# A change to a kernel

A Trainium2 kernel in raw Bass. Each change is traced through the code before it is run; then its result is given, and at the end why.

## The inputs

From the reference program:

~~~python
D_MODEL = 1024
BATCH = 1
SEQ = 512
DEPTH = 2
PLE_DIM = 256
FOX_HEADS = 8
FOX_HEAD_DIM = 64
FOX_WIDTH = FOX_HEADS * FOX_HEAD_DIM
HG_HEADS = 4
HG_KEY_DIM = 128
HG_VAL_DIM = 128
HG_WIDTH = HG_HEADS * HG_VAL_DIM
MIX_WIDTH = FOX_WIDTH + HG_WIDTH
IN_COLS = 3 * FOX_WIDTH + FOX_HEADS + 4 * HG_WIDTH
QUERY_BLOCK = 128
HG_CHUNK = 32
PEER_HEADS = 8
PEER_N_KEYS = 128
PEER_N_EXPERTS = PEER_N_KEYS * PEER_N_KEYS
PEER_QUERY_DIM = 256
PEER_HALF_DIM = PEER_QUERY_DIM // 2
PEER_TOPK = 16
PEER_TOKEN_BLOCK = 128
DEEPNORM_ALPHA = (2 * DEPTH) ** 0.25
DEEPNORM_BETA = (8 * DEPTH) ** -0.25
LN_EPS = 1e-5
RMS_EPS = 1e-6
MASK_VALUE = -1e30
LB_FLOOR = 1e-30
kernel_name = 'hybrid_fox_hgrn2_peer_deepnorm'
_drawn_inputs = setup_inputs
def setup_inputs(seed: int = 0) -> dict:
    key = jax.random.key(seed)
    ks = jax.random.split(key, 24)
    def nrm(k, shape, std):
        return std * jax.random.normal(k, shape, jnp.float32)
    beta = DEEPNORM_BETA
    col_scale = jnp.concatenate([
        jnp.ones((2 * FOX_WIDTH,), jnp.float32),
        jnp.full((FOX_WIDTH,), beta, jnp.float32),
        jnp.ones((FOX_HEADS + 2 * HG_WIDTH,), jnp.float32),
        jnp.full((HG_WIDTH,), beta, jnp.float32),
        jnp.ones((HG_WIDTH,), jnp.float32)])
    return {
        'x': nrm(ks[0], (BATCH, SEQ, D_MODEL), 1.0),
        'p': nrm(ks[1], (DEPTH, BATCH, SEQ, PLE_DIM), 1.0),
        'emb_ln_g': 1.0 + nrm(ks[2], (D_MODEL,), 0.02),
        'emb_ln_b': nrm(ks[3], (D_MODEL,), 0.02),
        'w_in': nrm(ks[4], (DEPTH, D_MODEL, IN_COLS), D_MODEL ** -0.5) * col_scale,
        'fox_fb': 1.0 + nrm(ks[5], (DEPTH, FOX_HEADS), 0.5),
        'fox_norm_g': 1.0 + nrm(ks[6], (DEPTH, FOX_WIDTH), 0.02),
        'hg_lb_logits': nrm(ks[7], (DEPTH, HG_HEADS * HG_KEY_DIM), 0.5),
        'hg_norm_g': 1.0 + nrm(ks[8], (DEPTH, HG_WIDTH), 0.02),
        'w_out': nrm(ks[9], (DEPTH, MIX_WIDTH, D_MODEL), beta * MIX_WIDTH ** -0.5),
        'ln1_g': 1.0 + nrm(ks[10], (DEPTH, D_MODEL), 0.02),
        'ln1_b': nrm(ks[11], (DEPTH, D_MODEL), 0.02),
        'peer_wq': nrm(ks[12], (DEPTH, D_MODEL, PEER_HEADS * PEER_QUERY_DIM), D_MODEL ** -0.5),
        'peer_keys': nrm(ks[13], (DEPTH, PEER_HEADS, 2, PEER_N_KEYS, PEER_HALF_DIM), PEER_HALF_DIM ** -0.5),
        'peer_u': nrm(ks[14], (DEPTH, PEER_N_EXPERTS, D_MODEL), D_MODEL ** -0.5),
        'peer_v': nrm(ks[15], (DEPTH, PEER_N_EXPERTS, D_MODEL), beta * PEER_HEADS ** -0.5),
        'ple_gate_w': nrm(ks[16], (DEPTH, D_MODEL, D_MODEL), D_MODEL ** -0.5),
        'ple_w': nrm(ks[17], (DEPTH, PLE_DIM, D_MODEL), beta * PLE_DIM ** -0.5),
        'ln2_g': 1.0 + nrm(ks[18], (DEPTH, D_MODEL), 0.02),
        'ln2_b': nrm(ks[19], (DEPTH, D_MODEL), 0.02),
    }
def setup_inputs(seed=0):
    import zlib
    import numpy as np
    out = dict(_drawn_inputs(seed))
    spreads = {}
    factors = {'fox_norm_g': 5.213, 'hg_norm_g': 7.826}
    for name, (base, spread) in spreads.items():
        noise = np.random.default_rng([zlib.crc32(name.encode()), seed]).standard_normal(out[name].shape)
        drawn = base * np.exp(spread * noise) if base else spread * noise
        out[name] = __import__('jax').numpy.asarray(drawn.astype(out[name].dtype))
    for name, factor in factors.items():
        out[name] = (out[name] * factor).astype(out[name].dtype)
    return out
~~~

## The kernel

This version passes the check below. Parts that the changes do not touch are left out, as marked.

~~~python
from contextlib import ExitStack
import concourse.bass as bass
from concourse import mybir
P = 128
T = 512
D = 1024
NT = T // P
NC = D // P
FH, FD = 8, 64
FW = FH * FD
HH, HD = 4, 128
HW = HH * HD
IN_COLS = 3 * FW + FH + 4 * HW
PH, NK, TOPK = 8, 128, 16
NE = NK * NK
SLOTS = PH * TOPK
PLE = 256
BANKS = 8
PANEL = 512
KC = NC // 2
RING = 4
GROUP = 4
UPANELS = NK // GROUP
CHUNK = 4
TB = P // 4
BLOCKS = T // TB
PAIR = 2
LEVELS = 8
STAIR = [TOPK // (a + 1) for a in range(TOPK)]
CAND = sum(STAIR)
LN_EPS, RMS_EPS, LB_FLOOR, MASK = 1e-5, 1e-6, 1e-30, -1e30
LN_SPLIT = 2.0 ** 60
ALU = mybir.AluOpType
ACT = mybir.ActivationFunctionType
# ... lines 35 to 38 left out
AX_X = mybir.AxisListType.X
class Signal:
    def __init__(self, sem, per_layer, before=0):
        self.sem, self.per_layer, self.before, self.made = sem, per_layer, before, 0
def build(nc, x, pT, emb_g, emb_b, w_in, fox_fb, fox_g, lbl, hg_g, w_out, ln1_g, ln1_b,
          wq, keysT, u, v, gate_w, ple_w, ln2_g, ln2_b, consts, out):
    DEPTH = w_in.shape[0]
    ALPHA = (2 * DEPTH) ** 0.25
    SCALE = FD ** -0.5
    act_dram = nc.dram_tensor("act_scratch", (DEPTH, UPANELS, P, GROUP * T), F32).ap()
    gate_dram = nc.dram_tensor("gate_scratch", (DEPTH, BLOCKS, P, NK, TB), F32).ap()
    c0 = 3 * FW + FH
    MIXER_PANELS = [(w_in, c0 + HW), (w_in, c0), (w_in, 0), (w_in, FW), (w_in, 2 * FW),
                    (w_in, c0 + 2 * HW), (w_in, c0 + 3 * HW), (w_out, 0), (w_out, PANEL)] + \
                   [(wq, PANEL * j) for j in range(4)]
    GATE_PANELS = [(gate_w, 0), (gate_w, PANEL)]
    K_U = 1 + 2 * len(MIXER_PANELS)
    K_GATE = K_U + 2 * UPANELS
    K_PLE, K_V = K_GATE + 2 * len(GATE_PANELS), K_GATE + 2 * len(GATE_PANELS) + 1
    LOADS = K_V + 2 * UPANELS
    S_GATE = 2 + KC * (K_U - 1)
    SPLITS = S_GATE + KC * 2 * len(GATE_PANELS)
    with ExitStack() as ctx:
        def sb(name, shape, dt=F32):
            return ctx.enter_context(nc.sbuf_tensor(name, shape, dt))
        names = []
        def sig(name, per_layer, before=0):
            s = Signal(ctx.enter_context(nc.semaphore(name)), per_layer, before)
            names.append((name, s))
            return s
        ps = ctx.enter_context(nc.psum_tensor("ps", [P, BANKS, 512], F32))
        h = sb("h", [P, NT, D])
        hT_hi = sb("hT_hi", [P, NC, T], F32R)
# ... lines 72 to 74 left out
        ng = sb("ng", [P, 2, 512])
# ... lines 76 to 78 left out
        def half(name, n):
            return shared.enter_context(nc.sbuf_tensor(name, [P, n], F32R))
# ... lines 81 to 99 left out
        level_mask = cst[:, 384:384 + LEVELS * P]
# ... lines 101 to 103 left out
        def part(at, *shape):
            n = 1
            for s in shape:
                n *= s
            ap = arena[:, at:at + n]
            if len(shape) == 2:
                return ap.rearrange("p (a b) -> p a b", b=shape[1])
            if len(shape) == 3:
                return ap.rearrange("p (a b c) -> p a b c", b=shape[1], c=shape[2])
            return ap
# ... lines 114 to 116 left out
        QE = part(0, LEVELS - 1, T)
        KE = part(3584, LEVELS - 1, T)
        gt = [part(2048 * j, HH, T) for j in range(3)]
        hqT = part(7168, HH, T)
        kT = part(9216, HH, T)
# ... lines 122 to 126 left out
        mix = part(21504, NT, D)
# ... lines 128 to 148 left out
        AT = work[:, 0:2048].rearrange("p (a l n) -> p a l n", a=2, n=P)
# ... lines 150 to 152 left out
        rinv = sb("rinv", [P, 2])
        state = sb("state", [P, HH, HD])
        kdT = sb("kdT", [P, 2, P])
        eblast = sb("eblast", [P, HH * NT])
        ssq = sb("ssq", [P, 16])
        lb_in = sb("lb_in", [P, DEPTH, HH])
        lb_all = sb("lb_all", [P, DEPTH, HH])
        lb_t = sb("lb_t", [P, 2, HH])
        lb = sb("lb", [P, 2, HH])
# ... lines 162 to 179 left out
        gains_in = sig("gains_in", 32)
# ... lines 181 to 188 left out
        var_ready = sig("var_ready", 4, 1)
        root_ready = sig("root_ready", 4, 1)
        casts = sig("casts", 0, 2)
        dve_step = sig("dve_step", 271, 15)
        act_step = sig("act_step", 1)
        turned = sig("turned", 3 * NC)
        hT_hi_ready = sig("hT_hi_ready", 3 * NC)
# ... lines 196 to 215 left out
        NS = FH * NT
        scored = sig("scored", NS)
        nmax_ready = sig("nmax_ready", NS)
        probs_ready = sig("probs_ready", NS)
        probs_turned = sig("probs_turned", NS)
        probsT_ready = sig("probsT_ready", NS)
        pv_done = sig("pv_done", NS)
        fox_out = sig("fox_out", NS)
        lev_ready = sig("lev_ready", HH)
        lev_exp = sig("lev_exp", HH)
        lev_mul = sig("lev_mul", HH)
        a_done = sig("a_done", 2 * HH * NT)
        at_ready = sig("at_ready", 2 * HH * NT)
        o_done = sig("o_done", HH * NT)
        o_out = sig("o_out", HH * NT)
        kd_turned = sig("kd_turned", HH * (NT - 1))
        kdT_ready = sig("kdT_ready", HH * (NT - 1))
        u_done = sig("u_done", HH * (NT - 1))
        state_ready = sig("state_ready", HH * (NT - 1))
        mix_ready = sig("mix_ready", 2)
        pre1 = sig("pre1", 8)
        pq_act = sig("pq_act", 8)
# ... lines 238 to 247 left out
        SEGS = [0, 1, 3, 5, 7, 8]
        NG = T // CHUNK
# ... lines 250 to 273 left out
        def settle(eng, passed):
            eng.sem_inc(passed.sem, 1)
        class Program:
            def __init__(self, eng, layer):
                self.eng, self.layer = eng, layer
            def need(self, s, n):
                self.eng.wait_ge(s.sem, self.layer * s.per_layer + (s.before + n))
            def mark(self, ins, s, n=1):
                ins.then_inc(s.sem, n)
                s.made += n
                return s.made
            def link(self, ins, s):
                self.need(s, self.mark(ins, s))
        def product(pr, n):
            if n % 4 < 3:
                pr.need(products, n // 4 * 3 + n % 4 + 1)
            else:
                pr.need(ring_used, 2 + 2 * KC * (n // 4 + 1))
        G_T1 = 0
        G_PROJ = G_T1 + NC
        G_FOX = G_PROJ + 29
        G_HG = G_FOX + 3 * NS
        G_T2 = G_HG + 4 * HH * NT + 2 * HH * (NT - 1) - HH * NT
        G_OUT = G_T2 + NC
        G_T3 = G_OUT + 8
        G_Q = G_T3 + NC
        G_PLE = 0
        def bank(g):
            return ps[:, g % BANKS, :]
        def fox_group(kind, s):
            g = G_FOX
            for st in range(NS + 2):
                for k in range(3):
                    q = st - k
                    if 0 <= q < NS:
                        if (k, q) == (kind, s):
                            return g
                        g += 1
        def hg_group(kind, j):
            g = G_HG
            for jj in range(HH * NT):
                for k in (0, 1, 3, 2, 4):
                    if k >= 3 and jj % NT == NT - 1:
                        continue
                    if (k, jj) == (kind, j):
                        return g
                    g += 1
        @block.sync
# ... lines 322 to 347 left out
                def row(a):
                    return a[at].rearrange("l d -> (l d)").partition_broadcast(P)
# ... lines 350 to 387 left out
        def _(pe):
# ... lines 389 to 393 left out
            with pe.Fori(0, DEPTH) as layer:
                pr = Program(pe, layer)
                freed = []
                def take(g, release):
                    assert g == len(freed), (g, len(freed))
                    if g >= BANKS:
                        pr.need(*freed[g - BANKS])
                    freed.append(release)
                    return bank(g)
                def turn(src, g0, n):
                    for c in range(NC):
                        o = take(g0 + c, (hT_lo_ready, n * NC + c + 1))
                        for i in range(NT):
                            mm = nc.tensor.transpose(o[:, i * P:(i + 1) * P], src[:, i, c * P:(c + 1) * P], ident)
                        pr.mark(mm, turned)
                    pr.need(hT_lo_ready, (n + 1) * NC)
                used = [0]
                def next_chunk():
                    pr.need(ring_lo_ready, used[0] + 1)
                    at = (used[0] % RING) * PANEL
                    return [w[:, at:at + PANEL] for w in (ring_hi, ring_lo)]
                def matmul3(o, lhs, rhs, start, stop):
                    for n, (a, b_) in enumerate(((1, 0), (0, 1), (0, 0))):
                        mm = nc.tensor.matmul(o, lhs[a], rhs[b_], start=(start and n == 0), stop=(stop and n == 2))
                    return mm
# ... lines 419 to 455 left out
                for st in range(NS + 2):
# ... lines 457 to 474 left out
                    if 0 <= st - 2:
                        s = st - 2
                        hd, i = s // NT, s % NT
                        o = take(fox_group(2, s), (fox_out, s + 1))
                        pr.need(probsT_ready, s + 1)
                        for j in range(i + 1):
                            mm = nc.tensor.matmul(o[:, 0:FD], probsT[:, s % 2, j * P:(j + 1) * P],
                                                  fv[:, j, hd * FD:(hd + 1) * FD], start=(j == 0), stop=(j == i))
                        pr.mark(mm, pv_done)
                pr.need(hdec_ready, 1)
                pr.need(v_ready, 8)
                for j in range(HH * NT):
                    hd, i = j // NT, j % NT
                    toks = slice(i * P, (i + 1) * P)
                    if i == 0:
                        pr.need(lev_mul, hd + 1)
                    for half in range(2):
                        o = take(hg_group(half, j), (at_ready, 2 * j + half + 1))
                        for k in range(4):
                            lev = 4 * half + k
                            kk = kT[:, hd, toks] if lev == 0 else KE[:, lev - 1, toks]
                            qq = hqT[:, hd, toks] if lev == 0 else QE[:, lev - 1, toks]
                            mm = nc.tensor.matmul(o[:, k * P:(k + 1) * P], kk, qq, start=True, stop=True)
                        pr.mark(mm, a_done)
                    up = hd * (NT - 1) + i
                    if i < NT - 1:
                        o = take(hg_group(3, j), (kdT_ready, up + 1))
                        pr.mark(nc.tensor.transpose(o[:, 0:P], kd[:, hd, toks], ident), kd_turned)
                    o = take(hg_group(2, j), (o_out, j + 1))
                    vv = hi[:, i, hd * HD:(hd + 1) * HD]
                    if i > 0:
                        pr.need(state_ready, up)
                        nc.tensor.matmul(o[:, 0:HD], qe[:, hd, toks], state[:, hd, :], start=True, stop=False)
                    pr.need(at_ready, 2 * j + 2)
                    for lev in range(LEVELS):
                        mm = nc.tensor.matmul(o[:, 0:HD], AT[:, j % 2, lev, :], vv,
# ... lines 511 to 537 left out
                def first_products(q, r, g):
                    tile = q * (2 * GROUP) + (r * GROUP + g + 1)
                    pe.wait_ge(u_lo_ready.sem, layer * NK + tile)
                    pe.wait_ge(gelu_done.sem, layer * NK + tile)
                    for c in range(NC):
                        mm = matmul3(bank(g), [x_[:, g % 2, c, :] for x_ in (u_hi, u_lo)],
                                     [x_[:, c, :] for x_ in (hT_hi, hT_lo)], c == 0, c == NC - 1)
                    mm.then_inc(a_full.sem, 1)
                def turn_table(i):
                    pr.need(table_ready, i + 1)
                    if i > 0:
                        pr.need(tab_ready, i)
                    for k in range(3):
                        mm = nc.tensor.transpose(bank(4)[:, k * P:(k + 1) * P], table[:, k, :], ident)
                    pr.mark(mm, table_turned)
# ... lines 553 to 593 left out
                def second_products(q, r, start=False, stop=False):
                    for g in range(GROUP):
                        tile = layer * NK + q * (2 * GROUP) + (r * GROUP + g + 1)
                        pe.wait_ge(v_lo_ready.sem, tile + v_lo_ready.before)
                        pe.wait_ge(w_lo_ready.sem, tile)
                        for k in range(BANKS):
                            i, half = k // 2, k % 2
                            mm = matmul3(bank(k), [x_[:, g, i * P:(i + 1) * P] for x_ in (w_hi, w_lo)],
                                         [x_[:, g, half * 512:(half + 1) * 512] for x_ in (v_hi, v_lo)],
                                         start and g == 0, stop and g == GROUP - 1)
                        mm.then_inc(y_done.sem, 1)
# ... lines 605 to 613 left out
        def _(act):
# ... lines 615 to 619 left out
            act.wait_ge(lb_shift.sem, 1)
            nc.scalar.activation(lb_in[:], lb_in[:], ACT.Exp).then_inc(lb_exp.sem, 1)
            act.wait_ge(var_ready.sem, 1)
            nc.scalar.activation(rstd[:], rstd[:], ACT.Sqrt).then_inc(root_ready.sem, 1)
            with act.Fori(0, DEPTH) as layer:
                pr = Program(act, layer)
                def turn(g0, n):
                    for c in range(NC):
                        pr.need(turned, n * NC + c + 1)
                        pr.mark(nc.scalar.copy(hT_hi[:, c, :], bank(g0 + c)), hT_hi_ready)
                def root(n, var):
                    pr.need(var_ready, n)
                    pr.mark(nc.scalar.activation(var, var, ACT.Sqrt), root_ready)
# ... lines 633 to 657 left out
                for i in range(NT):
                    product(pr, 24 + i)
                    pr.mark(nc.scalar.activation(silu[:, i, :], bank(G_PROJ + 25 + i), ACT.Sigmoid), hg_sig)
                for s in range(NS):
                    n = (s % NT + 1) * P
                    pr.need(nmax_ready, s + 1)
                    if s >= 2:
                        pr.need(probs_turned, s - 1)
                        pr.need(fox_out, s - 1)
                    pr.mark(nc.scalar.activation(probs[:, s % 2, 0:n], bank(fox_group(0, s))[:, 0:n], ACT.Exp,
                                                 scale=SCALE, bias=nmax[:, s % 2:s % 2 + 1],
                                                 accum_out=psum_p[:, s % 2:s % 2 + 1]), probs_ready)
                root(1, ssq[:, 0:NT])
                for hd in range(HH):
                    pr.need(lev_ready, hd + 1)
                    pr.mark(nc.scalar.activation(KE, KE, ACT.Exp), lev_exp)
                    for i in range(NT - 1):
                        up = hd * (NT - 1) + i
                        pr.need(kd_turned, up + 1)
                        if up >= 2:
                            pr.need(u_done, up - 1)
                        pr.mark(nc.scalar.copy(kdT[:, up % 2, :], bank(hg_group(3, hd * NT + i))[:, 0:P]), kdT_ready)
                root(2, ssq[:])
                turn(G_T2, 1)
                root(3, rstd[:])
                turn(G_T3, 2)
                for g in range(0, 16, 2):
                    product(pr, 36 + g)
                    pr.mark(nc.scalar.copy(pqT[:, g, :], bank(G_Q + g)), pq_act)
                for g in range(4 * NT):
                    pr.need(key_scored, g + 1)
                    pr.mark(nc.scalar.copy(scores_all[:, g // 4, (g % 4) * 512:(g % 4 + 1) * 512], bank(g)), score_sb)
                def split_u(q, r, g):
                    tile = q * (2 * GROUP) + (r * GROUP + g)
                    slot = (K_U + g // PAIR) % 2
                    if g % PAIR == 0:
                        act.wait_ge(panel_in[slot].sem, layer * panel_in[slot].per_layer +
                                    (q * 32 + 16 * r + 16 * ((K_U + g // PAIR) // 2 + 1)))
                    nc.scalar.copy(u_hi[:, g % 2].rearrange("p c n -> p (c n)"),
                                   panel[:, slot, g % PAIR * D:(g % PAIR + 1) * D]).then_inc(u_hi_ready.sem, 1)
                def activations(q, r, g, ahead=True):
                    tile = q * (2 * GROUP) + (r * GROUP + g + 1)
                    act.wait_ge(a_full.sem, layer * NK + tile)
# ... lines 701 to 716 left out
                def table_by_token(i):
                    pr.need(table_turned, i + 1)
                    pr.mark(nc.scalar.copy(tabT[:, 0:3, i * P:(i + 1) * P],
                                           bank(4)[:, 0:3 * P].rearrange("p (k t) -> p k t", k=3)), tab_ready)
                def exponentials(i):
                    pr.need(sel_shift, i + 1)
                    pr.mark(nc.scalar.activation(gate_e[:], gate_e[:], ACT.Exp), sel_exp)
# ... lines 724 to 757 left out
                def fetch(n, r):
                    act.dma_start(wact[:, r].rearrange("p g t -> p (g t)"),
                                  act_dram[bass.ds(layer, 1), bass.ds(n, 1)].rearrange("l n p c -> p (l n c)")
                                  ).then_inc(act_in[r].sem, 16)
                    act.dma_start(gin[:, r].rearrange("p j g t -> p j (g t)"),
                                  gate_dram[bass.ds(layer, 1), :, :, bass.ds(n * GROUP, GROUP), :]
                                  .rearrange("l j p g t -> p (l j) (g t)")).then_inc(gate_in[r].sem, 16)
# ... lines 765 to 771 left out
                def split_v(q, r):
                    for g in range(GROUP):
                        slot = (K_V + g // PAIR) % 2
                        if g % PAIR == 0:
                            act.wait_ge(panel_in[slot].sem, layer * panel_in[slot].per_layer +
                                        (q * 32 + 16 * r + 16 * ((K_V + g // PAIR) // 2 + 1)))
                        act.wait_ge(y_done.sem, layer * NK + q * (2 * GROUP) + (r * GROUP + g + 1))
                        nc.scalar.copy(v_hi[:, g], panel[:, slot, g % PAIR * D:(g % PAIR + 1) * D]
                                       ).then_inc(v_hi_ready.sem, 1)
                        if g == 0:
                            act.wait_ge(w_ready.sem, layer * UPANELS + q * 2 + (r + 1))
                        nc.scalar.copy(w_hi[:, g], wact[:, r, g]).then_inc(w_hi_ready.sem, 1)
                with act.Fori(0, UPANELS // 2 - 1) as q:
                    for r in range(2):
# ... lines 786 to 792 left out
        def _(pool):
# ... lines 794 to 796 left out
            with pool.Fori(0, DEPTH) as layer:
                pr = Program(pool, layer)
                def split(src, n, e):
                    at = slice(e % RING * PANEL, e % RING * PANEL + PANEL)
                    pool.wait_ge(ring_used.sem, layer * SPLITS + n)
                    nc.gpsimd.tensor_tensor(ring_hi[:, at], src, zeros, ALU.subtract).then_inc(ring_hi_ready.sem, 1)
                    pool.wait_ge(ring_hi_ready.sem, layer * SPLITS + n)
                    nc.gpsimd.tensor_tensor(ring_lo[:, at], src, ring_hi[:, at].bitcast(F32),
                                            ALU.subtract).then_inc(ring_lo_ready.sem, 1)
                def split_panels(first, end, k0, n0):
                    with pool.Fori(first, end) as j:
                        for r in range(2):
                            slot = panel_in[(k0 + r) % 2]
                            pool.wait_ge(slot.sem, layer * slot.per_layer + j * 16 + 16 * ((k0 + r) // 2 + 1))
                            settle(pool, pool_passed)
                            for c in range(KC):
                                split(panel[:, (k0 + r) % 2, c * PANEL:(c + 1) * PANEL],
                                      j * (2 * KC) + (n0 + r * KC + c + 1), n0 + r * KC + c)
# ... lines 815 to 817 left out
                for e in range(2):
                    split(panel[:, 0, e * PANEL:(e + 1) * PANEL], e + 1, e)
                split_panels(0, 7, 1, 2)
                pr.need(turned, 2 * NC)
                settle(pool, pool_passed)
                split_panels(7, len(MIXER_PANELS), 1, 2)
                def low_parts(k0, hi_ready, lo_ready, ring, hi_, lo_):
                    with pool.Fori(0, UPANELS // 2) as q:
                        for r in range(2):
                            for g in range(GROUP):
                                raw = panel[:, (k0 + g // PAIR) % 2, g % PAIR * D:(g % PAIR + 1) * D]
                                pool.wait_ge(hi_ready.sem, layer * NK + q * (2 * GROUP) + (r * GROUP + g + 1))
                                at = slice(g % ring * D, (g % ring + 1) * D)
                                nc.gpsimd.tensor_tensor(lo_[:, at], raw, hi_[:, at].bitcast(F32), ALU.subtract
                                                        ).then_inc(lo_ready.sem, 1)
# ... lines 833 to 836 left out
        def _(dve):
            before = [0]
            def first(ins):
                ins.then_inc(dve_step.sem, 1)
                before[0] += 1
                dve.wait_ge(dve_step.sem, before[0])
            def norm(src, step, root, signal):
                for i in range(NT):
                    for k in range(2):
# ... lines 846 to 884 left out
            dve.wait_ge(emb_in.sem, 32)
            def root0(ins):
                ins.then_inc(var_ready.sem, 1)
                dve.wait_ge(root_ready.sem, 1)
            norm(h, first, root0, lambda ins: ins.then_inc(h_ready.sem, 1))
            assert before[0] == dve_step.before, before[0]
            dve.wait_ge(const_in.sem, 16)
            nc.vector.tensor_copy(ident_b, ident).then_inc(casts.sem, 1)
            nc.vector.tensor_copy(cmask_b, cmask).then_inc(casts.sem, 1)
            with dve.Fori(0, DEPTH) as layer:
                pr = Program(dve, layer)
                def step(ins):
                    n = pr.mark(ins, dve_step)
                    pr.need(dve_step, n)
                    settle(dve, dve_passed)
                def root(ins):
                    pr.need(root_ready, pr.mark(ins, var_ready))
                def turn(g0, n):
                    for c in range(NC):
                        pr.need(hT_hi_ready, n * NC + c + 1)
                        pr.mark(nc.vector.tensor_tensor(hT_lo[:, c, :], bank(g0 + c), hT_hi[:, c, :].bitcast(F32),
                                                        ALU.subtract), hT_lo_ready)
# ... lines 907 to 960 left out
                for st in range(NS + 2):
# ... lines 962 to 979 left out
                    if 0 <= st - 2:
# ... lines 981 to 983 left out
                        if s >= 1:
                            pr.need(fox_out, s)
                        step(nc.vector.reciprocal(rinv[:, 0:1], psum_p[:, s % 2:s % 2 + 1]))
                        pr.need(pv_done, s + 1)
                        pr.mark(nc.vector.tensor_scalar(mix[:, i, hd * FD:(hd + 1) * FD],
                                                        bank(fox_group(2, s))[:, 0:FD], rinv[:, 0:1], None, ALU.mult),
                                fox_out)
                sq = gt[0]
                pr.need(pv_done, NS)
                pr.need(fox_out, NS)
                step(nc.vector.tensor_tensor(sq, mix[:, :, 0:FW], mix[:, :, 0:FW], ALU.mult))
                step(nc.vector.tensor_reduce(ssq[:, 0:NT], sq, AX_X, ALU.add))
                root(nc.vector.tensor_scalar(ssq[:, 0:NT], ssq[:, 0:NT], 1.0 / FW, RMS_EPS, ALU.mult, ALU.add))
                step(nc.vector.reciprocal(ssq[:, 0:NT], ssq[:, 0:NT]))
                pr.need(gains_in, 32)
                for i in range(NT):
                    last = nc.vector.scalar_tensor_tensor(out=mix[:, i, 0:FW], in0=mix[:, i, 0:FW],
                                                          scalar=ssq[:, i:i + 1], in1=ng[:, 0, :],
                                                          op0=ALU.mult, op1=ALU.mult)
                pr.mark(last, mix_ready)
                for hd in range(HH):
                    if hd > 0:
                        pr.need(a_done, 2 * NT * hd)
                    for lev in range(1, LEVELS):
                        m = 2 ** (lev - 1)
                        bb = b[:, hd, :].rearrange("p (g a m) -> p g a m", a=2, m=m)
                        dd = KE[:, lev - 1, :].rearrange("p (g a m) -> p g a m", a=2, m=m)
                        mid = bb[:, :, 0, m - 1:m].to_broadcast([P, T // (2 * m), m])
                        nc.vector.tensor_tensor(dd[:, :, 0, :], mid, bb[:, :, 0, :], ALU.subtract)
                        last = nc.vector.tensor_tensor(dd[:, :, 1, :], bb[:, :, 1, :], mid, ALU.subtract)
                    pr.mark(last, lev_ready)
                    pr.need(lev_exp, hd + 1)
                    def over_levels(ap):
                        return ap.rearrange("p (o t) -> p o t", o=1).to_broadcast([P, LEVELS - 1, T])
                    step(nc.vector.tensor_tensor(QE, KE, over_levels(hqT[:, hd, :]), ALU.mult))
                    pr.mark(nc.vector.tensor_tensor(KE, KE, over_levels(kT[:, hd, :]), ALU.mult), lev_mul)
                    for i in range(NT):
                        j = hd * NT + i
                        if j >= 2:
                            pr.need(o_done, j - 1)
                        for half in range(2):
                            pr.need(a_done, 2 * j + half + 1)
                            pr.mark(nc.vector.tensor_tensor(
                                AT[:, j % 2, 4 * half:4 * half + 4, :].rearrange("p l n -> p (l n)"),
                                bank(hg_group(half, j)), level_mask[:, half * 512:(half + 1) * 512], ALU.mult),
                                at_ready)
                        pr.need(o_done, j + 1)
                        pr.mark(nc.vector.tensor_copy(mix[:, i, FW + hd * HD:FW + (hd + 1) * HD],
                                                      bank(hg_group(2, j))[:, 0:HD]), o_out)
                        if i < NT - 1:
                            up = hd * (NT - 1) + i
                            pr.need(u_done, up + 1)
                            upd = bank(hg_group(4, j))[:, 0:HD]
                            if i == 0:
                                ins = nc.vector.tensor_copy(state[:, hd, :], upd)
                            else:
                                pr.need(state_ready, up)
                                ins = nc.vector.scalar_tensor_tensor(out=state[:, hd, :], in0=state[:, hd, :],
                                                                     scalar=eblast[:, j:j + 1], in1=upd,
                                                                     op0=ALU.mult, op1=ALU.add)
                            pr.mark(ins, state_ready)
                pr.need(o_out, HH * NT)
                pr.need(mix_ready, 1)
                o_hg = mix[:, :, FW:2 * FW]
                step(nc.vector.tensor_tensor(sq, o_hg, o_hg, ALU.mult))
                step(nc.vector.tensor_reduce(ssq[:], sq.rearrange("p i (h n) -> p (i h) n", n=HD), AX_X, ALU.add))
                root(nc.vector.tensor_scalar(ssq[:], ssq[:], 1.0 / HD, RMS_EPS, ALU.mult, ALU.add))
                step(nc.vector.reciprocal(ssq[:], ssq[:]))
                for i in range(NT):
                    for hd in range(HH):
                        cols = slice(FW + hd * HD, FW + (hd + 1) * HD)
                        last = nc.vector.scalar_tensor_tensor(
                            out=mix[:, i, cols], in0=mix[:, i, cols], scalar=ssq[:, i * HH + hd:i * HH + hd + 1],
                            in1=ng[:, 1, hd * HD:(hd + 1) * HD], op0=ALU.mult, op1=ALU.mult)
                step(last)
                pr.mark(nc.vector.tensor_tensor(o_hg, o_hg, silu, ALU.mult), mix_ready)
# ... lines 1060 to 1074 left out
                with dve.Fori(0, NT) as i:
                    tile = layer * NT + i
                    TILE_STEPS = 43
                    at_entry = dve_step.made
                    count = [0]
                    def tstep(ins):
                        ins.then_inc(dve_step.sem, 1)
                        count[0] += 1
                        dve.wait_ge(dve_step.sem, layer * dve_step.per_layer + i * TILE_STEPS +
                                    (dve_step.before + at_entry + count[0]))
                        settle(dve, dve_passed)
# ... lines 1086 to 1143 left out
                    nc.vector.tensor_tensor(gate, gate_e[:], gsum[:, 1, :].rearrange("p (h o) -> p h o", o=1)
                                            .to_broadcast([P, PH, TOPK]), ALU.mult).then_inc(table_ready.sem, 1)
                    dve.wait_ge(table_ready.sem, tile + 1)
                    settle(dve, dve_passed)
# ... lines 1148 to 1177 left out
                def weights(q, r):
                    dve.wait_ge(act_in[r].sem, layer * act_in[r].per_layer + (q * 16 + 16))
                    dve.wait_ge(gate_in[r].sem, layer * gate_in[r].per_layer + (q * 16 + 16))
                    ww = wact[:, r].rearrange("p g (j t) -> p g j t", t=TB)
                    nc.vector.tensor_tensor(ww, ww, gin[:, r].rearrange("p j g t -> p g j t"),
                                            ALU.mult).then_inc(w_ready.sem, 1)
                def low_weights(q, r):
                    for g in range(GROUP):
                        dve.wait_ge(w_hi_ready.sem, layer * NK + q * (2 * GROUP) + (r * GROUP + g + 1))
                        nc.vector.tensor_tensor(w_lo[:, g], wact[:, r, g], w_hi[:, g].bitcast(F32),
                                                ALU.subtract).then_inc(w_lo_ready.sem, 1)
# ... lines 1189 to 1208 left out
        def _(sp):
            sp.wait_ge(h_ready.sem, NT + DEPTH * 2 * NT)
            sp.dma_start(out.rearrange("(i p) d -> p i d", p=P), h[:]).then_inc(out_sent.sem, 16)
            sp.wait_ge(out_sent.sem, 16)
# ... lines 1213 to 1215 left out
def constants():
# ... lines 1217 to 1220 left out
    iota = np.tile(np.arange(P), (P, 1))
    s, t = r[:, None], r[None, :]
    levels = [s == t]
    for lev in range(1, LEVELS):
        m = 2 ** (lev - 1)
        levels.append((s // (2 * m) == t // (2 * m)) & (s % (2 * m) < m) & (t % (2 * m) >= m))
    starts = np.tile((np.arange(T) % P != 0), (P, 1))
    return np.ascontiguousarray(np.concatenate([ident, causal, iota] + levels + [starts], axis=1).astype(np.float32))
def kernel(**inputs):
# ... lines 1230 to 1253 left out
    for name, val in arrays.items():
        val = np.ascontiguousarray(val)
        feed[f"in_{name}"] = val
        args[name] = nc.dram_tensor(f"in_{name}", val.shape, mybir.dt.from_np(val.dtype), kind="ExternalInput").ap()
    args["out"] = nc.dram_tensor("out_h", (T, D), F32, kind="ExternalOutput").ap()
# ... lines 1259 to 1262 left out
~~~

## The check

Each version is built for the chip and then run in the instruction-level simulator with its race detector on. The run must end, and the outputs must be finite and agree with the reference within bounds. A version can fail by a data race, a semaphore race, a deadlock, NaN or inf, wrong values, a read of memory that it has not written, or a refusal by the build. The simulator fills memory that was never written with NaN and refuses most reads of bytes that still belong to an earlier tile.

## Change 1, to the kernel above

~~~diff
--- before.py
+++ after.py
@@ -155,6 +155,7 @@
         kdT = sb("kdT", [P, 2, P])
         eblast = sb("eblast", [P, HH * NT])
         ssq = sb("ssq", [P, 16])
+        fox_ssq = sb("fox_ssq", [P, NT])
         lb_in = sb("lb_in", [P, DEPTH, HH])
         lb_all = sb("lb_all", [P, DEPTH, HH])
         lb_t = sb("lb_t", [P, 2, HH])
@@ -189,7 +190,7 @@
         var_ready = sig("var_ready", 4, 1)
         root_ready = sig("root_ready", 4, 1)
         casts = sig("casts", 0, 2)
-        dve_step = sig("dve_step", 271, 15)
+        dve_step = sig("dve_step", 263, 15)
         act_step = sig("act_step", 1)
         turned = sig("turned", 3 * NC)
         hT_hi_ready = sig("hT_hi_ready", 3 * NC)
@@ -221,9 +222,12 @@
         probsT_ready = sig("probsT_ready", NS)
         pv_done = sig("pv_done", NS)
         fox_out = sig("fox_out", NS)
-        lev_ready = sig("lev_ready", HH)
-        lev_exp = sig("lev_exp", HH)
-        lev_mul = sig("lev_mul", HH)
+        NH = HH * NT
+        lev_ready = sig("lev_ready", NH)
+        lev_exp = sig("lev_exp", NH)
+        lev_q = sig("lev_q", NH)
+        lev_mul = sig("lev_mul", NH)
+        squares = sig("squares", 1 + NH)
         a_done = sig("a_done", 2 * HH * NT)
         at_ready = sig("at_ready", 2 * HH * NT)
         o_done = sig("o_done", HH * NT)
@@ -311,11 +315,11 @@
                         g += 1
         def hg_group(kind, j):
             g = G_HG
-            for jj in range(HH * NT):
-                for k in (0, 1, 3, 2, 4):
-                    if k >= 3 and jj % NT == NT - 1:
+            for jj in range(-1, HH * NT):
+                for k, q in ((0, jj + 1), (1, jj + 1), (3, jj), (2, jj), (4, jj)):
+                    if not 0 <= q < HH * NT or (k >= 3 and q % NT == NT - 1):
                         continue
-                    if (k, jj) == (kind, j):
+                    if (k, q) == (kind, j):
                         return g
                     g += 1
         @block.sync
@@ -483,11 +487,10 @@
                         pr.mark(mm, pv_done)
                 pr.need(hdec_ready, 1)
                 pr.need(v_ready, 8)
-                for j in range(HH * NT):
+                def level_products(j):
                     hd, i = j // NT, j % NT
                     toks = slice(i * P, (i + 1) * P)
-                    if i == 0:
-                        pr.need(lev_mul, hd + 1)
+                    pr.need(lev_mul, j + 1)
                     for half in range(2):
                         o = take(hg_group(half, j), (at_ready, 2 * j + half + 1))
                         for k in range(4):
@@ -496,6 +499,12 @@
                             qq = hqT[:, hd, toks] if lev == 0 else QE[:, lev - 1, toks]
                             mm = nc.tensor.matmul(o[:, k * P:(k + 1) * P], kk, qq, start=True, stop=True)
                         pr.mark(mm, a_done)
+                level_products(0)
+                for j in range(NH):
+                    hd, i = j // NT, j % NT
+                    toks = slice(i * P, (i + 1) * P)
+                    if j + 1 < NH:
+                        level_products(j + 1)
                     up = hd * (NT - 1) + i
                     if i < NT - 1:
                         o = take(hg_group(3, j), (kdT_ready, up + 1))
@@ -667,16 +676,31 @@
                     pr.mark(nc.scalar.activation(probs[:, s % 2, 0:n], bank(fox_group(0, s))[:, 0:n], ACT.Exp,
                                                  scale=SCALE, bias=nmax[:, s % 2:s % 2 + 1],
                                                  accum_out=psum_p[:, s % 2:s % 2 + 1]), probs_ready)
-                root(1, ssq[:, 0:NT])
-                for hd in range(HH):
-                    pr.need(lev_ready, hd + 1)
-                    pr.mark(nc.scalar.activation(KE, KE, ACT.Exp), lev_exp)
-                    for i in range(NT - 1):
-                        up = hd * (NT - 1) + i
-                        pr.need(kd_turned, up + 1)
-                        if up >= 2:
-                            pr.need(u_done, up - 1)
-                        pr.mark(nc.scalar.copy(kdT[:, up % 2, :], bank(hg_group(3, hd * NT + i))[:, 0:P]), kdT_ready)
+                pr.need(fox_out, NS)
+                for i in range(NT):
+                    last = nc.scalar.activation(hT_hi[:, i, :], mix[:, i, 0:FW], ACT.Square,
+                                                accum_out=fox_ssq[:, i:i + 1])
+                pr.mark(last, squares)
+                for st in range(-3, NH):
+                    if st + 3 < NH:
+                        pr.need(lev_ready, st + 4)
+                        i = (st + 3) % NT
+                        ke = KE[:, :, i * P:(i + 1) * P]
+                        pr.mark(nc.scalar.activation(ke, ke, ACT.Exp), lev_exp)
+                    if st >= 0:
+                        hd, i = st // NT, st % NT
+                        if i < NT - 1:
+                            up = hd * (NT - 1) + i
+                            pr.need(kd_turned, up + 1)
+                            if up >= 2:
+                                pr.need(u_done, up - 1)
+                            pr.mark(nc.scalar.copy(kdT[:, up % 2, :], bank(hg_group(3, st))[:, 0:P]), kdT_ready)
+                        pr.need(o_out, st + 1)
+                        pr.mark(nc.scalar.activation(hT_hi[:, NT + hd, i * P:(i + 1) * P],
+                                                     mix[:, i, FW + hd * HD:FW + (hd + 1) * HD], ACT.Square,
+                                                     accum_out=ssq[:, i * HH + hd:i * HH + hd + 1]), squares)
+                    if st == 0:
+                        root(1, fox_ssq[:])
                 root(2, ssq[:])
                 turn(G_T2, 1)
                 root(3, rstd[:])
@@ -818,6 +842,12 @@
                 for e in range(2):
                     split(panel[:, 0, e * PANEL:(e + 1) * PANEL], e + 1, e)
                 split_panels(0, 7, 1, 2)
+                for j in range(NH):
+                    hd, i = j // NT, j % NT
+                    ke = KE[:, :, i * P:(i + 1) * P]
+                    pr.need(lev_q, j + 1)
+                    pr.mark(nc.gpsimd.tensor_tensor(ke, ke, kT[:, hd:hd + 1, i * P:(i + 1) * P].to_broadcast(
+                        [P, LEVELS - 1, P]), ALU.mult), lev_mul)
                 pr.need(turned, 2 * NC)
                 settle(pool, pool_passed)
                 split_panels(7, len(MIXER_PANELS), 1, 2)
@@ -988,65 +1018,73 @@
                         pr.mark(nc.vector.tensor_scalar(mix[:, i, hd * FD:(hd + 1) * FD],
                                                         bank(fox_group(2, s))[:, 0:FD], rinv[:, 0:1], None, ALU.mult),
                                 fox_out)
-                sq = gt[0]
-                pr.need(pv_done, NS)
-                pr.need(fox_out, NS)
-                step(nc.vector.tensor_tensor(sq, mix[:, :, 0:FW], mix[:, :, 0:FW], ALU.mult))
-                step(nc.vector.tensor_reduce(ssq[:, 0:NT], sq, AX_X, ALU.add))
-                root(nc.vector.tensor_scalar(ssq[:, 0:NT], ssq[:, 0:NT], 1.0 / FW, RMS_EPS, ALU.mult, ALU.add))
-                step(nc.vector.reciprocal(ssq[:, 0:NT], ssq[:, 0:NT]))
-                pr.need(gains_in, 32)
-                for i in range(NT):
-                    last = nc.vector.scalar_tensor_tensor(out=mix[:, i, 0:FW], in0=mix[:, i, 0:FW],
-                                                          scalar=ssq[:, i:i + 1], in1=ng[:, 0, :],
-                                                          op0=ALU.mult, op1=ALU.mult)
-                pr.mark(last, mix_ready)
-                for hd in range(HH):
-                    if hd > 0:
-                        pr.need(a_done, 2 * NT * hd)
+                def fox_norm():
+                    pr.need(squares, 1)
+                    root(nc.vector.tensor_scalar(fox_ssq[:], fox_ssq[:], 1.0 / FW, RMS_EPS, ALU.mult, ALU.add))
+                    step(nc.vector.reciprocal(fox_ssq[:], fox_ssq[:]))
+                    pr.need(gains_in, 32)
+                    for i in range(NT):
+                        last = nc.vector.scalar_tensor_tensor(out=mix[:, i, 0:FW], in0=mix[:, i, 0:FW],
+                                                              scalar=fox_ssq[:, i:i + 1], in1=ng[:, 0, :],
+                                                              op0=ALU.mult, op1=ALU.mult)
+                    pr.mark(last, mix_ready)
+                def exponents(j):
+                    hd, i = j // NT, j % NT
+                    toks = slice(i * P, (i + 1) * P)
+                    if j >= NT:
+                        pr.need(a_done, 2 * (j - NT) + 2)
                     for lev in range(1, LEVELS):
                         m = 2 ** (lev - 1)
-                        bb = b[:, hd, :].rearrange("p (g a m) -> p g a m", a=2, m=m)
-                        dd = KE[:, lev - 1, :].rearrange("p (g a m) -> p g a m", a=2, m=m)
-                        mid = bb[:, :, 0, m - 1:m].to_broadcast([P, T // (2 * m), m])
+                        bb = b[:, hd, toks].rearrange("p (g a m) -> p g a m", a=2, m=m)
+                        dd = KE[:, lev - 1, toks].rearrange("p (g a m) -> p g a m", a=2, m=m)
+                        mid = bb[:, :, 0, m - 1:m].to_broadcast([P, P // (2 * m), m])
                         nc.vector.tensor_tensor(dd[:, :, 0, :], mid, bb[:, :, 0, :], ALU.subtract)
                         last = nc.vector.tensor_tensor(dd[:, :, 1, :], bb[:, :, 1, :], mid, ALU.subtract)
                     pr.mark(last, lev_ready)
-                    pr.need(lev_exp, hd + 1)
-                    def over_levels(ap):
-                        return ap.rearrange("p (o t) -> p o t", o=1).to_broadcast([P, LEVELS - 1, T])
-                    step(nc.vector.tensor_tensor(QE, KE, over_levels(hqT[:, hd, :]), ALU.mult))
-                    pr.mark(nc.vector.tensor_tensor(KE, KE, over_levels(kT[:, hd, :]), ALU.mult), lev_mul)
-                    for i in range(NT):
-                        j = hd * NT + i
-                        if j >= 2:
-                            pr.need(o_done, j - 1)
-                        for half in range(2):
-                            pr.need(a_done, 2 * j + half + 1)
-                            pr.mark(nc.vector.tensor_tensor(
-                                AT[:, j % 2, 4 * half:4 * half + 4, :].rearrange("p l n -> p (l n)"),
-                                bank(hg_group(half, j)), level_mask[:, half * 512:(half + 1) * 512], ALU.mult),
-                                at_ready)
-                        pr.need(o_done, j + 1)
-                        pr.mark(nc.vector.tensor_copy(mix[:, i, FW + hd * HD:FW + (hd + 1) * HD],
-                                                      bank(hg_group(2, j))[:, 0:HD]), o_out)
-                        if i < NT - 1:
-                            up = hd * (NT - 1) + i
-                            pr.need(u_done, up + 1)
-                            upd = bank(hg_group(4, j))[:, 0:HD]
-                            if i == 0:
-                                ins = nc.vector.tensor_copy(state[:, hd, :], upd)
-                            else:
-                                pr.need(state_ready, up)
-                                ins = nc.vector.scalar_tensor_tensor(out=state[:, hd, :], in0=state[:, hd, :],
-                                                                     scalar=eblast[:, j:j + 1], in1=upd,
-                                                                     op0=ALU.mult, op1=ALU.add)
-                            pr.mark(ins, state_ready)
+                def times_queries(j):
+                    hd, i = j // NT, j % NT
+                    toks = slice(i * P, (i + 1) * P)
+                    pr.need(lev_exp, j + 1)
+                    pr.mark(nc.vector.tensor_tensor(QE[:, :, toks], KE[:, :, toks], hqT[:, hd:hd + 1, toks]
+                                                    .to_broadcast([P, LEVELS - 1, P]), ALU.mult), lev_q)
+                def masked(j):
+                    if j >= 2:
+                        pr.need(o_done, j - 1)
+                    for half in range(2):
+                        pr.need(a_done, 2 * j + half + 1)
+                        pr.mark(nc.vector.tensor_tensor(
+                            AT[:, j % 2, 4 * half:4 * half + 4, :].rearrange("p l n -> p (l n)"),
+                            bank(hg_group(half, j)), level_mask[:, half * 512:(half + 1) * 512], ALU.mult),
+                            at_ready)
+                def outputs(j):
+                    hd, i = j // NT, j % NT
+                    pr.need(o_done, j + 1)
+                    pr.mark(nc.vector.tensor_copy(mix[:, i, FW + hd * HD:FW + (hd + 1) * HD],
+                                                  bank(hg_group(2, j))[:, 0:HD]), o_out)
+                    if i < NT - 1:
+                        up = hd * (NT - 1) + i
+                        pr.need(u_done, up + 1)
+                        upd = bank(hg_group(4, j))[:, 0:HD]
+                        if i == 0:
+                            ins = nc.vector.tensor_copy(state[:, hd, :], upd)
+                        else:
+                            pr.need(state_ready, up)
+                            ins = nc.vector.scalar_tensor_tensor(out=state[:, hd, :], in0=state[:, hd, :],
+                                                                 scalar=eblast[:, j:j + 1], in1=upd,
+                                                                 op0=ALU.mult, op1=ALU.add)
+                        pr.mark(ins, state_ready)
+                pr.need(pv_done, NS)
+                pr.need(fox_out, NS)
+                for st in range(-3, NH):
+                    for stage, ahead in ((masked, 1), (outputs, 0), (times_queries, 2), (exponents, 3)):
+                        if 0 <= st + ahead < NH:
+                            stage(st + ahead)
+                    if st == 0:
+                        fox_norm()
                 pr.need(o_out, HH * NT)
                 pr.need(mix_ready, 1)
+                pr.need(squares, 1 + NH)
                 o_hg = mix[:, :, FW:2 * FW]
-                step(nc.vector.tensor_tensor(sq, o_hg, o_hg, ALU.mult))
-                step(nc.vector.tensor_reduce(ssq[:], sq.rearrange("p i (h n) -> p (i h) n", n=HD), AX_X, ALU.add))
                 root(nc.vector.tensor_scalar(ssq[:], ssq[:], 1.0 / HD, RMS_EPS, ALU.mult, ALU.add))
                 step(nc.vector.reciprocal(ssq[:], ssq[:]))
                 for i in range(NT):
~~~

### Trace

1. The diff in order.
 - New SBUF tile `fox_ssq` [P, 4], 16 bytes per partition.
 - `dve_step` goes from 271 to 263 per layer.
 - `lev_ready`, `lev_exp` and `lev_mul` go from 4 to 16 per layer. `lev_q` (16) and `squares` (17) are new.
 - `hg_group` gets a new order: level products run one chunk ahead.
 - PE: `level_products(j)` is pulled one chunk ahead.
 - ACT: four Squares into `hT_hi`, then a software pipeline over `st` with exp of chunk st+3, the kdT copy of chunk st, and the Square of chunk st. `root(1)` comes at st 0.
 - Pool: 16 in-place multiplies on `KE` between the two `split_panels` calls.
 - DVE: stages `masked`, `outputs`, `times_queries`, `exponents`, with `fox_norm` after st 0. The squares and reduces are removed.

2. `dve_step` count. Removed `step` calls are 2 for the fox square and reduce, 4 for the QE products (one per head), and 2 for the hg square and reduce, 8 in all. 271 - 8 = 263. The two reciprocals and `step(last)` stay. The count agrees.

3. Space and operand legality. 16 bytes of growth is small. The Pool operands `KE` and `kT` are SBUF slices [P, 7, 128], one of them broadcast, so Pool touches no PSUM. ACT Square reads `mix` and writes 512 (or 128) columns of `hT_hi`, with accumulators in `fox_ssq` and `ssq`. Indices i and NT+hd lie in 0..7 = NC. Nothing illegal is printed.

4. Bank order. Does `hg_group` match PE's `take` calls? For jj = -1 only (0,0) and (1,0) survive, since q = -1 fails `0 <= q` for kinds 3, 2 and 4. They are offsets 0 and 1. For jj = 0: (0,1)=2, (1,1)=3, (3,0)=4, (2,0)=5, (4,0)=6. PE calls `level_products(0)`, `level_products(1)`, kd transpose, output, then the state update. At jj = 15 kinds 0 and 1 have q = 16 and drop out, and 3 and 4 drop by `NT - 1`, leaving (2,15). The total is 32 + 16 + 24 = 72, and `G_T2` gives 64 + 24 - 16 = 72. The assert in `take` holds.

5. Pool placement. Could Pool sit on `lev_q` while PE still needs ring chunks? `split_panels(0, 7, ...)` finishes panels 0 to 6, which are the seven `w_in` panels; `w_out` starts at 7. PE reaches `w_out` only after the hg part. No cycle arises there.

6. Fill of the pipeline, st = -3, -2, -1, run on each engine.
 - DVE st -3: only `exponents(0)`, so `lev_ready` = 1.
 - DVE st -2: `times_queries(0)` needs `lev_exp` 1, then `exponents(1)` makes `lev_ready` = 2.
 - DVE st -1: `masked(0)` needs `a_done` 1 and 2, then `times_queries(1)` needs `lev_exp` 2, then `exponents(2)` makes `lev_ready` = 3.
 - ACT st -3, -2, -1: waits `lev_ready` 1, 2, 3 and marks `lev_exp` 1, 2, 3.
 - Pool multiplies chunk 0 after `lev_q` 1, giving `lev_mul` 1; PE does `level_products(0)` and makes `a_done` = 2.

 Every wait here is met. PE `level_products(1)` gets `lev_mul` 2 from `lev_q` 2, so `a_done` becomes 4. PE then transposes kd for chunk 0 and `kd_turned` becomes 1.

7. First steady trip, st = 0, on DVE. The stage tuple is `((masked, 1), (outputs, 0), (times_queries, 2), (exponents, 3))`. `masked(1)` passes on `a_done` 3 and 4. `outputs(0)` comes next: `pr.need(o_done, 1)` is met, since PE's output product for i = 0 needs only `at_ready` 2. It marks `o_out` 1. Then, because i = 0 < 3, `pr.need(u_done, 1)`. `exponents(3)`, the only source of `lev_ready` 4, stands behind this wait in DVE's program.

8. The same trip on ACT. Can the copy that feeds `u_done` run? The iteration begins `if st + 3 < NH: pr.need(lev_ready, st + 4)`, so `lev_ready` must reach 4. Only after that and the exp come `pr.need(kd_turned, up + 1)` and the copy into `kdT[:, 0, :]` that marks `kdT_ready` 1. `lev_ready` stands at 3. ACT executes its queue in order, so the kdT copy stays behind the wait.

9. What does `u_done` 1 need from PE? The state-update product is in left-out lines. The printed facts are that `kdT` is written only by the ACT copy, that ACT's reuse of a slot waits `u_done` (`if up >= 2: pr.need(u_done, up - 1)`), and that the kd transpose bank is released by `kdT_ready`. So the product marking `u_done` reads `kdT`, and in the passing code it must be held by `kdT_ready`. The diff does not alter that wait.

10. The cycle for layer 0, closed:
 - DVE `outputs(0)` waits `u_done` 1;
 - PE's update waits `kdT_ready` 1;
 - ACT's copy stands behind `lev_ready` 4;
 - `lev_ready` 4 is marked by DVE `exponents(3)`, which stands behind `outputs(0)`.

 Does any other instruction raise `lev_ready`? Only `exponents` marks it, once per chunk, and chunk 3 is the fourth. Could the `layer` offset help? At layer 0 the threshold is exactly 4. In the old code ACT waited on `lev_ready` once per head and DVE marked it before any `u_done` wait of that head, so the cycle is new.

11. Remaining places. `QE` and `KE` reuse at j >= 4 waits `a_done` 2(j-4)+2, which covers both halves of the chunk four back. The removed `pr.need(a_done, 2*NT*hd)` is replaced by that. `hT_hi` as Square scratch is written after `fox_out` NS, after the projections that read it. `root(1)` stands in ACT's program behind the `lev_ready` wait and the `kdT` copy of the same trip, so it adds no earlier cycle. The race possibilities at later chunks lie beyond the stall.

12. Weighing. No build refusal or earlier race is visible before st = 0. The stall at `u_done` 1 against `lev_ready` 4 does not depend on timing and is met in the first chunk of layer 0. The forecast is that DVE, ACT and PE wait on each other there for ever. The one unseen link is PE's wait on `kdT_ready`, which the read of `kdT` makes necessary.

Verdict before the run: it deadlocks (chance of passing: 4 in 100).

### Result

The version deadlocked.

~~~text
DeadlockException: Deadlock detected!
simulate(): machine quiescent with 12 timeline(s) still parked — deadlock:
  Core 0: PE waits for ACT, ACT waits for DVE, DVE waits for PE.
  The program has branches, so an instruction said to be still to come may never run.
  Core 0: PE is stuck at I-2983 (Matmult, kernel.py:525): kdT_ready (Sem162) is 0 and must be >= 1. ACT I-9516 (TensorCopy, kernel.py:697) would add 1, but comes 2 instructions after I-9510, where ACT is stuck; 11 more instructions would add to it.
  Core 0: ACT is stuck at I-9510 (Activation, kernel.py:689): lev_ready (Sem152) is 3 and must be >= 4. DVE I-15477 (TensorTensor, kernel.py:1042) adds 1 on each pass of its loop, and DVE is stuck in that loop at I-15553; 15 more instructions would add to it.
  Core 0: DVE is stuck at I-15553 (TensorCopy, kernel.py:1069): u_done (Sem163) is 0 and must be >= 1. PE I-2983 (Matmult, kernel.py:525) would add 1, but PE is stuck at it; 11 more instructions would add to it.
  Core 0: SP is stuck at I-17919 (FusedRegOps, just before kernel.py:351): ring_lo_ready (Sem127) is 58 and must be >= 62. PL I-12446 (Tensor
~~~

## Trying a fix

Step 10 found it. The message agrees: PE lacks `kdT_ready` 1, ACT lacks `lev_ready` 4, DVE lacks `u_done` 1. A repair must free the `kdT` copy from the exponents three chunks ahead; reordering ACT does so and leaves DVE's stage order alone.

~~~diff
--- before.py
+++ after.py
@@ -683,9 +683,4 @@
                 pr.mark(last, squares)
                 for st in range(-3, NH):
-                    if st + 3 < NH:
-                        pr.need(lev_ready, st + 4)
-                        i = (st + 3) % NT
-                        ke = KE[:, :, i * P:(i + 1) * P]
-                        pr.mark(nc.scalar.activation(ke, ke, ACT.Exp), lev_exp)
                     if st >= 0:
                         hd, i = st // NT, st % NT
@@ -696,4 +691,10 @@
                                 pr.need(u_done, up - 1)
                             pr.mark(nc.scalar.copy(kdT[:, up % 2, :], bank(hg_group(3, st))[:, 0:P]), kdT_ready)
+                    if st + 3 < NH:
+                        pr.need(lev_ready, st + 4)
+                        e = (st + 3) % NT
+                        ke = KE[:, :, e * P:(e + 1) * P]
+                        pr.mark(nc.scalar.activation(ke, ke, ACT.Exp), lev_exp)
+                    if st >= 0:
                         pr.need(o_out, st + 1)
                         pr.mark(nc.scalar.activation(hT_hi[:, NT + hd, i * P:(i + 1) * P],
~~~

At trip `st` the copy needs only `kd_turned`, fed by exponentials up to chunk `st + 1`, which ACT finished earlier. It releases `u_done`, then DVE reaches `exponents(st + 3)` and ACT's Exp follows. The bank releases point to groups already drained, and no count changes. The risk is a race the stall hid, in the `QE`/`KE` slices, the `hT_hi` scratch or the arena parts of left-out lines; the printed waits seem to cover them. Chance of passing: 82 in 100.

The patched version passed the check.

The run confirms that moving the copy into `kdT` ahead of the `lev_ready` wait cures the cycle, and that no second fault shows; the patched version was not run on a chip. No wait or mark is dropped. The copy does not need `kd_turned` alone: from `up` 2 on it also waits for `u_done` `up - 1`, which belongs to an earlier update. What is given up is a little run-ahead: in a trip with a copy, the Exp now stands behind these waits and the copy. Placing `exponents` ahead of `outputs` in DVE's tuple is another place, untested. It would leave ACT's copy behind the `lev_ready` wait and move the mark ahead of the `u_done` wait, so a repair need not free the copy from the exponents, as was said before the run.

## Why change 1 failed

The deciding rule is in the code: a wait holds back everything later in its engine's program, and here three such waits form a ring. Before the change, DVE marked `lev_ready` once per head, ahead of every `u_done` wait of that head. A chip would hang too. The Trainium skill's page "Debugging Trainium Hangs" lists an unsatisfiable set of semaphore waits as a cause of hangs.

The trace in hindsight. Steps 7 to 10 decided it, and they hold. The recount of the other numbers holds as well: 2 + 4 + 2 = 8 removed steps give 263, and 32 + 16 + 24 = 72 groups agree with `G_T2`.

Step 9 rested on left-out lines: the product's wait for `kdT_ready` was inferred from the read of `kdT`. The message settles it with Matmult I-2983. Step 5 inferred that Pool's place between the panel calls closes no cycle, and step 11 argued that the reuse of `QE`, `KE` and `hT_hi` is ordered. The patched version keeps Pool's lines, the reuse waits and the use of `hT_hi` as scratch, and its run reports no fault there.

To carry over. When a loop is software-pipelined across engines, write out each engine's waits and marks for the first steady trip, and follow each wait for work ahead to the instruction that marks it. Such a wait may stand before the instruction that lets a partner finish the current chunk only if that mark can be reached without that instruction.
